# A change to a kernel

A Trainium2 kernel in raw Bass. Each change is traced through the code before it is run; then its result is given, and at the end why.

## The inputs

From the reference program:

~~~python
D_MODEL = 2048
BATCH = 1
SEQ = 128
DEPTH = 2
DEC_BATCH = 1
DEC_SEQ = 256
PAST_LEN = 128
GRID_W = 64
HEAD_DIM = 128
A_Q_HEADS = 8
A_KV_HEADS = 2
B_HEADS = 8
A_WIDTH = A_Q_HEADS * HEAD_DIM
A_KV_WIDTH = A_KV_HEADS * HEAD_DIM
B_WIDTH = B_HEADS * HEAD_DIM
L0_WIDTH = A_WIDTH + B_WIDTH
L0_IN = A_WIDTH + 2 * A_KV_WIDTH + 3 * B_WIDTH + L0_WIDTH
NA_WIN_H = 8
NA_WIN_W = 16
MLA_HEADS = 16
Q_LORA = 512
KV_LORA = 512
QK_NOPE = 128
QK_ROPE = 64
V_DIM = 128
L1_WIDTH = MLA_HEADS * V_DIM
L1_IN = Q_LORA + KV_LORA + QK_ROPE + L1_WIDTH
Q_BLOCK = 128
ROPE_THETA = 10000.0
EPS = 1e-6
NEG_INF = -1e30
kernel_name = 'hybrid_diffusion_prefix_step'
_drawn_inputs = setup_inputs
def setup_inputs(seed: int = 0) -> dict:
    key = jax.random.key(seed)
    ks = jax.random.split(key, 28)
    f32 = jnp.float32
    def nrm(k, shape, scale=1.0):
        return jax.random.normal(k, shape, f32) * scale
    def gain(k, n):
        return 1.0 + 0.05 * jax.random.normal(k, (n,), f32)
    D = D_MODEL
    return {
        'x_prompt': nrm(ks[0], (BATCH, SEQ, D)),
        'x_sample': nrm(ks[1], (DEC_BATCH, DEC_SEQ, D)),
        'cache_l0_a_k': nrm(ks[2], (DEC_BATCH, PAST_LEN, A_KV_HEADS, HEAD_DIM)),
        'cache_l0_a_v': nrm(ks[3], (DEC_BATCH, PAST_LEN, A_KV_HEADS, HEAD_DIM)),
        'cache_l0_b_k': nrm(ks[4], (DEC_BATCH, PAST_LEN, B_HEADS, HEAD_DIM)),
        'cache_l0_b_v': nrm(ks[5], (DEC_BATCH, PAST_LEN, B_HEADS, HEAD_DIM)),
        'cache_l1_ckv': nrm(ks[6], (DEC_BATCH, PAST_LEN, KV_LORA)),
        'cache_l1_krope': nrm(ks[7], (DEC_BATCH, PAST_LEN, QK_ROPE)),
        'c': nrm(ks[8], (DEC_BATCH, D)),
        'c_ctx': nrm(ks[9], (D,)),
        'l0_norm': gain(ks[10], D),
        'l0_ada_w': nrm(ks[11], (D, 3 * D), 0.5 * D ** -0.5),
        'l0_ada_b': nrm(ks[12], (3 * D,), 0.02),
        'l0_w_in': nrm(ks[13], (D, L0_IN), D ** -0.5),
        'l0_q_norm': gain(ks[14], HEAD_DIM),
        'l0_k_norm': gain(ks[15], HEAD_DIM),
        'l0_rpb': nrm(ks[16], (B_HEADS, 2 * NA_WIN_H - 1, 2 * NA_WIN_W - 1), 0.2),
        'l0_w_out': nrm(ks[17], (L0_WIDTH, D), L0_WIDTH ** -0.5),
        'l1_norm': gain(ks[18], D),
        'l1_ada_w': nrm(ks[19], (D, 3 * D), 0.5 * D ** -0.5),
        'l1_ada_b': nrm(ks[20], (3 * D,), 0.02),
        'l1_w_in': nrm(ks[21], (D, L1_IN), D ** -0.5),
        'l1_q_a_norm': gain(ks[22], Q_LORA),
        'l1_w_q_b': nrm(ks[23], (Q_LORA, MLA_HEADS * (QK_NOPE + QK_ROPE)), Q_LORA ** -0.5),
        'l1_kv_a_norm': gain(ks[24], KV_LORA),
        'l1_w_kv_b': nrm(ks[25], (KV_LORA, MLA_HEADS * (QK_NOPE + V_DIM)), KV_LORA ** -0.5),
        'l1_w_out': nrm(ks[26], (L1_WIDTH, D), L1_WIDTH ** -0.5),
        'final_norm': gain(ks[27], D),
    }
def setup_inputs(seed=0):
    import zlib
    import numpy as np
    out = dict(_drawn_inputs(seed))
    spreads = {}
    factors = {'cache_l0_a_k': 8.0,
     'cache_l0_a_v': 8.0,
     'cache_l0_b_k': 38.88,
     'cache_l0_b_v': 32.144,
     'cache_l1_ckv': 5.829,
     'cache_l1_krope': 8.0,
     'l0_q_norm': 8.0,
     'l0_rpb': 64.0,
     'l1_q_a_norm': 8.0,
     'l1_w_q_b': 2.676}
    for name, (base, spread) in spreads.items():
        noise = np.random.default_rng([zlib.crc32(name.encode()), seed]).standard_normal(out[name].shape)
        drawn = base * np.exp(spread * noise) if base else spread * noise
        out[name] = __import__('jax').numpy.asarray(drawn.astype(out[name].dtype))
    for name, factor in factors.items():
        out[name] = (out[name] * factor).astype(out[name].dtype)
    return out
~~~

## The kernel

This version passes the check below. Parts that the changes do not touch are left out, as marked.

~~~python
from contextlib import ExitStack
import numpy as np
import concourse.bass as bass
from concourse import mybir
F32 = mybir.dt.float32
F32R = mybir.dt.float32r
ALU = mybir.AluOpType
ACT = mybir.ActivationFunctionType
X = mybir.AxisListType.X
P = 128
D = 2048
KT = D // P
CH = 512
NT = 3
# ... lines 15 to 17 left out
GRID_W = 64
# ... lines 19 to 24 left out
SLOT = 1024
SPC = KT * CH // SLOT
KPS = SLOT // CH
RAW_RING, HI_RING, ADA_RING = 6, 3, 7
ADA_PAIRS = 5
# ... lines 30 to 36 stand in the diff
SC0 = HEAD ** -0.5
SC1 = (HEAD + ROPE) ** -0.5
GROUP = 4
LATENT = TOK - P
UNITS = GROUP * NT
# ... lines 42 to 45 left out
N_A, N_B, N_OUT, N_GATE, N_H = 2, 2, D // CH, D // CH, 4
EARLY = 12
LAST = 3
Y_CUT = D // 2
W_KV = 0
W_QA = W_KV + SPC
W_A = W_QA + SPC
W_B = W_A + N_A * 2 * SPC
W_O0 = W_B + (N_B * 4 - 1) * SPC
# ... lines 55 to 98 left out
RES_0, ROWS_0 = 1, 1
# ... lines 100 to 112 left out
def need(eng, sem, count):
    if count > 0:
        eng.wait_ge(sem, count)
# ... lines 116 to 122 left out
        self.before = Pair(index - 1) if index > 0 else None
# ... lines 124 to 135 left out
def build(nc, t_in, t_out):
    ctx = ExitStack()
    with ctx:
# ... lines 139 to 196 left out
        rows = sb("rows", [P, 6, CH])
# ... lines 198 to 230 left out
        gathered = sb("gathered", [P, 8])
        column = sb("column", [P, 33])
# ... lines 233 to 241 stand in the diff
        ada_flat = ada.rearrange("p r n -> p (r n)")
        ada_pair = [ada_flat[:, 2 * q * SLOT:2 * (q + 1) * SLOT] for q in range(3)]
# ... lines 244 to 251 left out
        AD = bank("ada_bank")
        S = [bank("scores0"), bank("scores1")]
        TB = bank("turned")
        OB = bank("attended")
        BX = [S[0], S[1], TB, OB]
        PAIR_BANKS = G + [AD]
        QUERY_BANKS = [G[0], G[1], AD, G[2]]
        QB = [S[0], S[1], OB]
# ... lines 260 to 268 left out
        v_in = [sem(f"v_in{i}") for i in range(V_RING)]; v_used = sem("v_used")
        gv_in = [sem(f"gv_in{i}") for i in range(V_RING)]; gv_used = sem("gv_used")
        column_set = sem("column_set"); summed = sem("summed")
        rows_free = sem("rows_free")
# ... lines 273 to 276 left out
        evac = sem("evac")
# ... lines 278 to 286 left out
        gate_done = sem("gate_done")
# ... lines 288 to 297 left out
        o_made = sem("o_made"); o_gated = sem("o_gated"); o_hi = sem("o_hi"); o_low = sem("o_low")
        grow_out = sem("grow_out"); gbc_in = sem("gbc_in"); res_in = sem("res_in")
        res_done = sem("res_done"); x1_out = sem("x1_out"); x1_last = [sem(f"x1_last{t}") for t in range(NT)]; y_left = sem("y_left"); y_right = sem("y_right"); gained = sem("gained")
        y_out = sem("y_out"); fn_in = sem("fn_in"); lc_in = sem("lc_in"); gain_in = sem("gain_in")
        x1_dram = nc.dram_tensor("x1_scratch", [P, NT, D], F32, kind="Internal").ap()
# ... lines 303 to 321 stand in the diff
        sums_at += [W_O0 + j for j in sorted(sums_in_out)]
        V_END = len(SUMS) * KT
# ... lines 324 to 358 left out
        def _(sp):
# ... lines 360 to 374 left out
            for e in range(1, SLICES):
                for half in range(2):
                    load_w(2 * e - 2 + half)
                    for q in range(2):
                        load_ada(SPC // 2 * e + 2 * half + q)
            load_w(W_A - 2)
            load_w(W_A - 1)
# ... lines 382 to 387 left out
            def load_spare():
                for n, place in enumerate(spare):
                    sp.dma_start(place, t_in["ada_all"][3 * HALVES + n]
# ... lines 391 to 398 stand in the diff
                at = 3 * HALVES + 2 * (KT - V_GATE + v % V_GATE) + v // V_GATE
                sp.dma_start(gate_ring[:, v % V_RING, :], t_in["ada_all"][at]).then_inc(gv_in[v % V_RING], 16)
            for w in range(W_A, W_A + 2):
                load_w(w)
            sp.wait_ge(ada_used, 2 * HALVES)
            in_order = list(visits)
            load_visit(visits[in_order[0]])
            for v in range(V_RING):
                load_sum(v)
            for w in range(W_A + 2, W_END):
                load_w(w)
                slot = w - RAW_RING
                if slot in in_order[:-1]:
                    load_visit(visits[in_order[in_order.index(slot) + 1]])
                for v in range(V_RING, V_END):
                    if sums_at[v - V_RING] == slot:
                        load_sum(v)
                if slot == W_O0 + 2 * SPC:
# ... lines 417 to 424 left out
            for t in range(NT):
# ... lines 426 to 430 left out
                sp.dma_start(out[:, Y_CUT:D], u[:, t, Y_CUT:D]).then_inc(y_out, 16)
            sp.wait_ge(y_out, 96)
        @block.tensor
        def _(pe):
# ... lines 435 to 467 left out
            def query_parts(w, m, n, bank_free):
                for at in range(SPC * HALF_BLOCKS * n // UNITS, SPC * HALF_BLOCKS * (n + 1) // UNITS):
# ... lines 470 to 473 left out
                    if k == 0 and b != 2:
                        pe.wait_ge(evac, m + min(b, NT - 1) + 1 - NT)
# ... lines 476 to 536 left out
            def ada_visit(slot):
                if slot not in visits:
                    return
                q = visits[slot]
                if q == 0:
                    need(pe, rows_free, ROWS_0)
                    need(pe, slice_copied, SLICES)
                for i in range(VISIT):
                    k, half = 2 * q + i // 2, i % 2
                    p = VISIT * q + i
                    landed(pe, p_in, p)
                    for gg in range(2):
# ... lines 549 to 560 stand in the diff
                if k == SHARED - 1:
                    last.then_inc(spare_used, 1)
            def add_partitions(bank_, half, sums):
                for gg in range(2):
                    g = 2 * half + gg
                    for v in range(2):
# ... lines 567 to 579 stand in the diff
                pe.wait_ge(x_free, X_QN)
                for half in range(2):
                    last = add_partitions(S[0], half, [[gate_acc[:, half, v, gg * CH:(gg + 1) * CH]
                                                        for gg in range(2)] for v in range(2)])
                last.then_inc(summed, 1)
            def ada_slice(e, visits):
                for v in visits:
                    if v == 0:
                        need(pe, slice_copied, e)
                    for half in range(2):
                        at = SPC * e + 2 * v + half
                        landed(pe, ada_in, at // 2)
                        slot = ada_pair[at // 2 % ADA_PAIRS][:, at % 2 * SLOT:(at % 2 + 1) * SLOT]
                        for kk in range(KPS):
                            k = 4 * v + 2 * half + kk
                            g = k % 4
                            last = pe.matmul(AD[32 * g:32 * g + 32, :], silu_c[:, k, :],
                                             slot[:, kk * CH:(kk + 1) * CH],
                                             start=(v == 0), stop=(v == 3), tile_position=(0, 32 * g))
                        last.then_inc(ada_used, 1)
            def gather_slice(e):
                need(pe, slice_copied, e + 1)
                need(pe, t_free, T_M + e)
                turn(TB, [rows[:, e % 2, b * P:(b + 1) * P] for b in range(4)]).then_inc(t_done, 1)
            def turn_tokens(k):
                if k >= len(QB):
                    before = k - len(QB)
# ... lines 607 to 632 left out
            def gate_slot(i, j):
# ... lines 634 to 636 left out
                for b in range(GROUP):
                    if j == 0:
                        pe.wait_ge(evac, M_G + i * GROUP + b - 3)
# ... lines 640 to 699 left out
            def first_chunks(e, c, tiles=range(NT)):
                if e == 0 and c == 1:
                    for half in range(2):
                        pe.wait_ge(x0_free[half], KT // 2)
# ... lines 704 to 719 left out
            for i in range(N_A):
# ... lines 721 to 741 left out
                for n in range(UNITS):
# ... lines 743 to 749 left out
                    for piece in (2 * n, 2 * n + 1) if i < N_A - 1 else ():
                        j = piece // NT
                        chunk_slot((W_A + SPC + j + i * (2 * SPC)), j, m + NT, tiles=[piece % NT])
                    if i == N_A - 1:
                        query_parts(W_A + SPC + i * (2 * SPC), m + NT, n, (rows_free, ROWS_0 + 1))
                    for j in beside(n):
                        ada_visit(W_A + SPC + j + i * (2 * SPC))
                attend_a(UNITS - 1)
            for i in range(N_B):
                w0, m = W_B + i * 4 * SPC, (M_B + i * M_B_PER)
                tau, n0 = (T_B + i * T_B_PER), (N_UB + i * UNITS)
                for j in range(3 * SPC):
                    if j == 3 * SPC - 1:
                        need(pe, t_free, tau + GROUP)
                        if i == N_B - 1:
                            pe.wait_ge(x_free, X_U0 + EARLY)
# ... lines 766 to 773 stand in the diff
                        need(pe, evac, m + NT)
                        pe.wait_ge(kc_in, 16 * (i + 1))
                        b = token_blocks(stage[1], h * P)
                        turn_in(tau + h, [b[0], kcache[:, h * P:(h + 1) * P], b[1], b[2]])
                    if i == N_B - 1 and early_u0(j):
# ... lines 779 to 787 left out
                for n in range(UNITS):
                    prob_turn(n0 + n, n % NT, tau + (GROUP + n))
                    if n + 2 < UNITS:
# ... lines 791 to 793 left out
                    if i == N_B - 1:
                        out_tile(X_U0, W_O0, M_O0, n)
                    else:
                        query_parts(w0 + 3 * SPC, m + (3 * NT), n, (evac, m))
                attend_b(UNITS - 1)
            finish_turned_chunk(X_U0, W_O0, M_O0, UNITS // NT, N_UH, T_H)
            for i in range(N_OUT - 1):
# ... lines 801 to 809 stand in the diff
            first_latent_chunk()
# ... lines 811 to 817 stand in the diff
                if k > 0:
                    pe.matmul(*low, start=False, stop=False)
                last = pe.matmul(AD[:, 0:TOK], kr_pair[:, k].rearrange("p s n -> p (s n)"), act_hi[:, k, :],
# ... lines 821 to 824 left out
            for i in range(N_GATE - 1):
                for j in range(SPC):
                    gate_slot(i, j)
                    if i == 0 and j == 0:
                        pe.wait_ge(evac, M_KR + 1)
# ... lines 830 to 836 stand in the diff
            for j in range(SPC):
                gate_slot(N_GATE - 1, j)
# ... lines 839 to 845 left out
            def rope_chunk(c):
# ... lines 847 to 849 left out
                for j in range(R_SLOTS):
# ... lines 851 to 853 left out
                    for t in range(NT):
                        if j == 0:
                            pe.wait_ge(evac, m + t + 1 - 4)
# ... lines 857 to 866 left out
            def turn_rope(index):
                c = index // 4
                pe.wait_ge(evac, M_R + (c + 1) * NT)
# ... lines 870 to 873 left out
            def pair_product(g, c):
# ... lines 875 to 880 left out
                pe.wait_ge(evac, g.m + c + 1 - 4)
# ... lines 882 to 949 left out
            def pair_attention(g, following):
                for t in range(NT):
# ... lines 952 to 960 left out
                    if following is None:
                        if t == 0:
                            pe.wait_ge(pair_low, PAIR_PRODUCTS * 2 * N_H - 1)
# ... lines 964 to 975 left out
                    if following is None:
                        if t == 0:
                            pe.wait_ge(pair_low, PAIR_PRODUCTS * 2 * N_H)
# ... lines 979 to 1003 left out
        def _(act):
# ... lines 1005 to 1039 left out
            def evacuate(m, w, outs, scale=1.0, banks=G):
                for t, out in enumerate(outs):
                    tile_done(m, w, t)
                    copy(out, banks[t][:], scale).then_inc(evac, 1)
            def copy_queries(m, w):
                for h in range(GROUP):
# ... lines 1046 to 1049 left out
                    copy(qT[:, h, :], QUERY_BANKS[h][:, 0:TOK]).then_inc(evac, 1)
            def evacuate_gate(m, w, col, tiles=range(NT), banks=G):
                for t in tiles:
                    tile_done(m, w, t)
                    copy(u[:, t, col:col + CH], banks[t][:], 0.5)
                    act.activation(stage[1][:, t, :], banks[t][:], ACT.Tanh, scale=0.5).then_inc(evac, 1)
# ... lines 1056 to 1074 left out
            def square_sums(rows_, sizes, at, width, before):
                for t, tile in enumerate(sizes):
                    if before + t > 0:
                        act.wait_ge(ss_ready, before + t)
# ... lines 1079 to 1088 left out
            def copy_slice(e):
                act.wait_ge(ada_used, SPC * (e + 1))
                need(act, t_done, T_M + e - 1)
                copy(rows[:, e % 2, :], AD[:]).then_inc(slice_copied, 1)
# ... lines 1093 to 1117 left out
            act.wait_ge(evac, NT)
# ... lines 1119 to 1122 left out
            for i in range(N_A):
                m, tau, n0 = (M_A + i * (2 * NT)), (T_A + i * T_A_PER), (N_UA + i * UNITS)
                for j in range(SPC):
# ... lines 1126 to 1133 left out
                    if j == 1:
# ... lines 1135 to 1138 left out
                        copy(k_group, v4[:, :, slice(i * HEAD, i * HEAD + HEAD)]).then_inc(group_copied, 1)
# ... lines 1140 to 1168 left out
            for i in range(N_B):
                m, tau = (M_B + i * M_B_PER), (T_B + i * T_B_PER)
                n0 = (N_UB + i * UNITS)
                for j in range(3 * SPC):
# ... lines 1173 to 1188 left out
                    if i == N_B - 1:
                        for k in early_u0(j):
                            turned_high(X_U0 + k, act_hi[:, k, :], TOK)
# ... lines 1192 to 1198 stand in the diff
                        evacuate_gate(m + (2 * NT), w_gate, i * CH + N_A * CH, [0, 1])
                    prob_copy(n0 + n, n % NT, tau + (GROUP + n))
                    if n + 2 < UNITS:
                        exponent(n0 + (n + 2), (n + 2) % NT, NEAR)
                    if n == 0:
                        evacuate_gate(m + (2 * NT), w_gate, i * CH + N_A * CH, [2])
                    for j in beside(n) if i < N_B - 1 else []:
# ... lines 1206 to 1209 left out
                    if i == N_B - 1 and n % NT == 1:
                        split_hi(W_O0 + 2 + n // NT)
            def chunk_squares(i, res, sums, tiles=range(NT)):
                cols = slice(i * CH, i * CH + CH)
# ... lines 1214 to 1245 left out
            act.wait_ge(v_used, V_END)
# ... lines 1247 to 1264 left out
            for c in range(2):
                for j in range(4 if c == 0 else 0, SPC):
                    if j == SPC - 1 and c == 0:
                        evacuate(M_QL, (W_QL + j), [stage[0][:, t, :] for t in range(NT)])
                    if j == SPC - 1 and c == 1:
                        act.wait_ge(vb_out, N_B * 16)
                        evacuate((M_QL + NT), (W_QL + SPC + j), [v4[:, kt, :] for kt in KEY_TILE])
                    split_hi(W_QL + c * SPC + j + 2)
            for t in range(NT):
                act.wait_ge(evac, M_QL + 1 + t)
# ... lines 1275 to 1277 left out
            copy(krot, AD[:, 0:TOK]).then_inc(evac, 1)
            split_hi(W_G + 1)
            for t in range(NT):
                act.wait_ge(evac, M_QL + NT + 1 + t)
                act.wait_ge(ss_ready, SS_LAT - 2 * NT + 1 + t)
                act.activation(stage[1][:, t, :], v4[:, KEY_TILE[t], :], ACT.Square,
                               accum_out=ss[:, NT + t:NT + t + 1]).then_inc(ss_ready, 1)
            for i in range(N_GATE):
# ... lines 1286 to 1292 stand in the diff
                            turned_high(X_CKV + j - 4, ckv_hi[:, j - 4, :], KEYS)
                    split_hi(W_G + i * SPC + j + 2)
                act.wait_ge(gate_done, (N_A + N_B) * NT + i * GROUP)
# ... lines 1296 to 1298 left out
                for b in range(GROUP):
# ... lines 1300 to 1306 left out
                    act.activation(gate_tanh[:, b, :], PAIR_BANKS[b][:, 0:TOK], ACT.Tanh, scale=0.5)\
                        .then_inc(evac, 1)
            turned_high(X_KR, kr_hi[:], KEYS)
            act.wait_ge(gate_done, (N_A + N_B) * NT + N_GATE * GROUP)
# ... lines 1311 to 1317 left out
            def rope_high(index):
                act.wait_ge(x_done, X_R + (index if index < 6 else 7) + 1)
                for h in range(2):
                    high, _, half = stack_halves(index, h)
                    copy(high, bank_of(X_R + index)[half, 0:TOK]).then_inc(rope_hi, 1)
            def pair_out(g, c):
# ... lines 1324 to 1330 left out
                if c < 2:
                    copy(qT[:, h + c, 0:P], bank_[:, 0:P], SC1)
                    copy(q_hi[:, h + c, P:TOK], bank_[:, P:TOK], SC1).then_inc(evac, 1)
                elif c < 4:
                    copy(kT[:, h + c - 2, 0:P], bank_[:, 0:P])
                    copy(k_hi[:, h + c - 2, P:KEYS], bank_[:, P:KEYS]).then_inc(evac, 1)
                elif c == 4:
                    copy(v4[:, 0, h * P:(h + 2) * P], bank_[:, 0:2 * P])
                    copy(v_hi[:, 1, h * P:(h + 2) * P], bank_[:, 2 * P:4 * P]).then_inc(evac, 1)
                else:
                    copy(v_hi[:, 2:4, h * P:(h + 2) * P],
                         bank_[:].rearrange("p (t d) -> p t d", t=2)).then_inc(evac, 1)
# ... lines 1343 to 1353 left out
            def turned_p_high(g, n):
                if n < 4:
                    need(act, o_made, 4 * (g.index - 1) + 3 + n % 2)
                if g.index == N_H and n == 2:
                    act.wait_ge(o_low, 2 * N_H)
# ... lines 1359 to 1364 left out
            def pair_attention(g, following):
                for t in range(NT):
# ... lines 1367 to 1373 left out
                    after, m = (g, n + 2) if t < NT - 1 else (following, 0)
# ... lines 1375 to 1405 left out
            def scale_left(t):
                act.wait_ge(rstd_ready, POW_Y + t + 1)
                act.wait_ge(gained, (N_OUT - 1) * NT)
                part = u[:, t, 0:Y_CUT]
                copy(part, part, rstd[:, t:t + 1]).then_inc(y_left, 1)
# ... lines 1411 to 1421 left out
        def _(dve):
# ... lines 1423 to 1461 left out
            def modulation(first, third, gain):
                for which in range(2):
                    x = first + which
                    dve.wait_ge(x_done, x + 1)
                    for v in range(2):
                        part = BX[x % 4][:].rearrange("p (j g q) -> p q g j", j=4, g=4)[:, v]
# ... lines 1468 to 1480 left out
            def modulation_slice(e):
                need(dve, t_done, T_M + e + 1)
                at = slice(KPS * e, KPS * (e + 1))
# ... lines 1484 to 1493 left out
            def add_rows(third_at, used, count):
                dve.wait_ge(used, count)
                dve.wait_ge(rows_in, 8 * 16)
                rows_at = rows[:, third_at, :]
                dve.tensor_tensor(rows_at, AD[:], rows_at, ALU.add).then_inc(rows_free, 1)
            def add_sums(third_at, part, bank_, count):
# ... lines 1500 to 1507 stand in the diff
                    return dve.tensor_scalar(out, slot, scalar, None, ALU.mult)
# ... lines 1509 to 1525 stand in the diff
                half, k = at // V_GATE, at % V_GATE
                landed(dve, gv_in, at)
                need(dve, gv_used, at)
                for v in range(2):
                    acc = gate_acc[:, half, v, :]
                    last = add_product(acc, gate_ring[:, at % V_RING, :], KT - V_GATE + k, v,
# ... lines 1532 to 1544 left out
            def token_sum(t, squares):
# ... lines 1546 to 1549 left out
                dve.tensor_scalar(ms[:, t:t + 1], total, 1.0 / D, EPS, ALU.mult, ALU.add).then_inc(ms_ready, 1)
            def last_residual(t, m, w_end):
# ... lines 1552 to 1555 left out
                dve.tensor_tensor(stage[0][:, t, :], G[t][:], gate_bc[:, min(t, 1), D - CH:D], ALU.mult)\
                    .then_inc(evac, 1)
                dve.wait_ge(evac, m + t + 1)
# ... lines 1559 to 1619 left out
            def finish_gate(m, gates, col, tiles=range(NT)):
                for t in tiles:
                    need(dve, evac, m + t + 1)
                    at = u[:, t, col:col + CH]
                    dve.scalar_tensor_tensor(out=at, in0=stage[1][:, t, :], scalar=1.0, in1=at,
                                             op0=ALU.add, op1=ALU.mult).then_inc(gate_done, 1)
                need(dve, gate_done, gates + tiles[-1] + 1)
            def finish_turned_gate(i):
                for b in range(GROUP):
                    at = gated[:, i * GROUP + b, :]
                    dve.wait_ge(evac, M_G + i * GROUP + b + 1)
                    dve.scalar_tensor_tensor(out=at, in0=gate_tanh[:, b, :], scalar=1.0, in1=at,
                                             op0=ALU.add, op1=ALU.mult).then_inc(gate_done, 1)
                dve.wait_ge(gate_done, (N_A + N_B) * NT + (i + 1) * GROUP)
# ... lines 1634 to 1639 left out
            def finish_turned_chunk(x, xh, w, first):
                split_lo(w + first + 2)
                for k in range(EARLY, KT):
# ... lines 1643 to 1648 stand in the diff
                own.add(dve.tensor_scalar(gain_q[:], gain_q[:], SC0, None, ALU.mult))
                for t in range(NT):
# ... lines 1651 to 1708 left out
            for half in range(2):
                dve.wait_ge(x0_free[half], KT // 2)
# ... lines 1711 to 1721 left out
            for i in range(N_A):
                m, tau, n0 = (M_A + i * (2 * NT)), (T_A + i * T_A_PER), (N_UA + i * UNITS)
                for j in range(SPC):
# ... lines 1725 to 1760 left out
                    if j in sums_in_a:
                        for v in range(2):
                            part_product(i * SPC + sums_in_a[j], v)
                for n in range(UNITS):
                    if n + 2 < UNITS:
# ... lines 1766 to 1770 left out
                    for j in beside(n):
                        split_lo(W_A + SPC + j + 2 + i * (2 * SPC))
                    part_product(i * SPC + 2 + n // 2, n % 2)
                output(n0 + (UNITS - 1), NT - 1, i * CH + (GROUP - 1) * P)
                if i == 0:
                    add_rows(2, p_used, P_END)
            for i in range(N_B):
                m, tau = (M_B + i * M_B_PER), (T_B + i * T_B_PER)
                n0, col = (N_UB + i * UNITS), (N_A + i) * CH
                if i == 0:
                    dve.wait_ge(o_done, n0)
# ... lines 1782 to 1789 stand in the diff
                        maximum(n0 + 1, 1, 0, True)
                    split_lo(W_B + i * 4 * SPC + j + 2)
                    if j in sums_in_b[i]:
                        for v in range(2):
                            part_product(sums_in_b[i][j], v)
                    if i == N_B - 1:
                        for k in early_u0(j):
                            low_block(X_U0, XH_U0, k)
                for n in range(UNITS):
                    if n + 2 < UNITS:
                        maximum(n0 + (n + 2), (n + 2) % NT, (n + 2) // NT, True)
                    if 1 <= n <= NT:
                        finish_gate(m + (2 * NT), ((N_A + i) * NT), col, [n - 1])
                    if n > 0:
                        output(n0 + (n - 1), (n - 1) % NT, col + (n - 1) // NT * P)
                    for j in beside(n) if i < N_B - 1 else []:
                        split_lo(W_B + (i * 4 + 3) * SPC + j + 2)
                    if i == 0 and n in sums_in_units:
                        part_product(sums_in_units[n], n % 2)
                    if i == N_B - 1 and n % NT == 2:
# ... lines 1810 to 1816 stand in the diff
            dve.wait_ge(res_in, 32)
            residual(0)
            for i in range(1, N_OUT - 1):
                for j in range(SPC):
                    split_lo(W_O0 + i * SPC + j + 2)
                    if SPC * i + j in sums_in_out:
                        for v in range(2):
                            part_product(sums_in_out[SPC * i + j], v)
                dve.wait_ge(evac, M_O0 + (i + 1) * NT)
                dve.wait_ge(res_in, 32 * (i + 1))
                residual(i * CH)
# ... lines 1828 to 1834 stand in the diff
            def trunk_sum(t):
                token_sum(t, SS_OUT0 + (N_OUT - 1) * NT)
# ... lines 1837 to 1841 left out
            first, rest = slice(0, D - CH), slice(D - CH, D)
# ... lines 1843 to 1916 left out
            for i in range(N_GATE - 1):
                for j in range(3 if i == 0 else 0, SPC):
# ... lines 1919 to 1925 stand in the diff
                if j < 4:
                    turned_low(X_QN + j, qn_hi[:, j, :], qn_lo[:, j, :], TOK, XH_QN + j)
# ... lines 1928 to 1932 left out
            def rope_low(index):
                for h in range(2):
                    high, low, half = stack_halves(index, h)
                    dve.wait_ge(rope_hi, 2 * index + h + 1)
                    last = dve.tensor_tensor(low, bank_of(X_R + index)[half, 0:TOK], high.bitcast(F32),
                                             ALU.subtract)
                last.then_inc(x_free, 1)
            for c in range(2):
                split_lo(W_R + c * R_SLOTS + 2)
                for t in range(1, NT):
                    dve.wait_ge(evac, M_R + c * NT + t + 1)
# ... lines 1944 to 1951 left out
            def pair_lower(g, c):
                at, bank_ = 2 * g.parity + c % 2, pair_bank(g.index, c)
                dve.wait_ge(evac, g.m + c + 1)
# ... lines 1955 to 1969 left out
            def scale(g, n):
                at = g.n + n
                part = prob[:, at % 3, 0:P if n < 2 else 3 * P]
# ... lines 1973 to 1975 left out
                dve.tensor_scalar(part, part, rinv[:, at % 4:at % 4 + 1], None, ALU.mult).then_inc(p_scaled, 1)
# ... lines 1977 to 1990 left out
            def out_low(g, h):
                head = 2 * g.index + h
                dve.wait_ge(o_hi, head + 1)
                dve.tensor_tensor(act_lo[:, head, :], gated[:, head, :], act_hi[:, head, :].bitcast(F32),
                                  ALU.subtract).then_inc(o_low, 1)
            def pair_attention(g, following):
                for t in range(NT):
# ... lines 1998 to 2018 left out
                    after, m = (g, n + 2) if t < NT - 1 else (following, 0)
# ... lines 2020 to 2057 left out
            dve.wait_ge(evac, M_O1 + NT)
# ... lines 2059 to 2081 left out
            def scale_middle(t):
                dve.wait_ge(rstd_ready, POW_Y + t + 1)
                part = u[:, t, Y_CUT:D - CH]
                dve.tensor_scalar(part, part, rstd[:, t:t + 1], None, ALU.mult).then_inc(y_right, 1)
            def scale_last(t):
                part = u[:, t, D - CH:D]
                dve.scalar_tensor_tensor(out=part, in0=part, scalar=rstd[:, t:t + 1], in1=fnorm[:, D - CH:D],
                                         op0=ALU.mult, op1=ALU.mult).then_inc(y_right, 1)
            for i in range(1, N_OUT - 1):
# ... lines 2091 to 2095 left out
                dve.wait_ge(evac, M_O1 + (i + 1) * NT)
# ... lines 2097 to 2119 left out
        def _(pool):
            def power(at, width):
                need(pool, ms_ready, at + 1)
                part = slice(0, width)
                pool.tensor_tensor(rstd[:, part], ms[:, part], mhalf[:, part], ALU.pow).then_inc(rstd_ready, 1)
# ... lines 2125 to 2132 left out
            pool.memset(rows[:, 2:6, :], 0.0).then_inc(rows_zero, 1)
# ... lines 2134 to 2154 left out
            for g in range(4):
# ... lines 2156 to 2158 left out
                pool.dma_start(rows[group, 3:6, :], bass.AP(b1.tensor, b1.offset + g * CH,
                                                            [[0, 2], [D, 3], [1, CH]])).then_inc(rows_in, 16)
# ... lines 2161 to 2168 left out
            for i in range(N_B):
                m, n0 = (M_B + i * M_B_PER), (N_UB + i * UNITS)
# ... lines 2171 to 2176 left out
                pool.dma_start(kcache[:], kc[:, slice(i * CH, i * CH + CH)]).then_inc(kc_in, 16)
                pool.dma_start(v4[:, 1, :], vc[:, slice(i * CH, i * CH + CH)]).then_inc(vc_in, 16)
# ... lines 2179 to 2183 left out
                    .then_inc(bias_ready, 1)
                need(pool, evac, m + NT)
# ... lines 2186 to 2193 stand in the diff
                pool.wait_ge(grow_out, 32 * (layer + 1))
# ... lines 2195 to 2201 stand in the diff
                pool.dma_start(stage[1][:, 0, :], t_in["x_prompt"][0][:, cols]).then_inc(res_in, 16)
                pool.dma_start(stage[1][:, 1:3, :],
# ... lines 2204 to 2214 left out
            pool.wait_ge(vb_out, N_B * 16)
            pool.dma_start(v4[:, 1, :], t_in["cache_l1_ckv"][0]).then_inc(lc_in, 16)
            pool.dma_start(krows[:, 1, 0, :], t_in["cache_l1_krope"][0]).then_inc(lc_in, 16)
            power(POW_LAT, 2 * NT)
# ... lines 2219 to 2225 stand in the diff
                pool.dma_start(stage[1], x1_dram[:, :, slice(i * CH, i * CH + CH)]).then_inc(res_in, 16)
            for t in range(NT):
                token_power(POW_Y, t)
            pool.wait_ge(side_out, 64)
            pool.wait_ge(kb_out, N_B * 16)
            pool.wait_ge(vb_out, N_B * 16)
# ... lines 2232 to 2235 left out
SS_OUT0 = (1 + 1 + N_A) * NT
SS_LAT = SS_OUT0 + N_OUT * NT + 2 * NT
def token_order():
    column, row = np.meshgrid(np.arange(GRID_W), np.arange(4), indexing="ij")
    token = row * GRID_W + column
    return np.concatenate([token[GRID_W // 2 - 1::-1].reshape(-1), token[GRID_W // 2:].reshape(-1)])
def slots(w, columns):
    out = []
    for c in columns:
        part = w[:, c:c + CH].reshape(KT // KPS, KPS, P, CH)
        out.append(part.transpose(0, 2, 1, 3).reshape(KT // KPS, P, SLOT))
    return out
def lay_out(x):
# ... lines 2249 to 2275 left out
    rows = np.stack([f["l0_ada_w"], f["l1_ada_w"]]).reshape(2, KT, P, 3, 2, SLOT)\
# ... lines 2277 to 2329 left out
~~~

## The check

Each version is built for the chip and then run in the instruction-level simulator with its race detector on. The run must end, and the outputs must be finite and agree with the reference within bounds. A version can fail by a data race, a semaphore race, a deadlock, NaN or inf, wrong values, a read of memory that it has not written, or a refusal by the build. The simulator fills memory that was never written with NaN and refuses most reads of bytes that still belong to an earlier tile. The race detector takes semaphore waits and drains, with what follows from them, as order. Queue order serves between TensorE's matmuls and transposes, except in the row-tile case below; on another engine it does not order a compute instruction's write after an earlier compute instruction's read, whatever the distance. It also counts as data races, when nothing orders them, two engines on one PSUM bank and 32-partition quadrant, reads included; two matmuls from different row tiles of one tiling mode into one bank and quadrant; and two Pool instructions in which different Q7 cores both read or both write the same 16 partitions, the cores being counted from each operand's start partition. A wait on an engine's compute instruction covers its earlier compute instructions. Most reads of SBUF or PSUM bytes last written under another tensor's name are refused, padding included.

## Change 1, to the kernel above

~~~diff
--- before.py
+++ after.py
@@ -30,7 +30,8 @@
 V_RING, P_RING = 3, 4
 SHARED = 2
 V_GATE = KT - SHARED
-SUMS = [(4, 0), (4, 1), (3, 0), (3, 1)]
+SUMS = [(4, 0), None, (4, 1), (3, 0), (3, 1)]
+VISITED = KT // 2
 SLICES = KT // KPS
 HALVES = 2 * KT
 EPS = 1e-6
@@ -233,9 +234,10 @@
         late_acc = sb("late_acc", [P, 2, CH], F32, at=late_at)
         bias_acc = sb("bias_acc", [P, 2, 2, CH], F32, at=bias_at)
         halves = ada.rearrange("p r (g n) -> p r g n", g=2)
-        early_of = [[rows[:, 0:2, :], u[:, 0:2, D - CH:D]], [halves[:, 0], halves[:, 1]],
-                    [halves[:, 2], halves[:, 3]], [halves[:, 2], halves[:, 3]]]
-        sums_of = early_of[:2] + [[rows[:, 0:2, :], late_acc[:]], [bias_acc[:, 0], bias_acc[:, 1]]]
+        gate_of = [[halves[:, 0], halves[:, 1]], [halves[:, 2], halves[:, 3]]]
+        scale_of = [[rows[:, 0:2, :], u[:, 0:2, D - CH:D]], [halves[:, 0], halves[:, 1]]]
+        early_shift = [halves[:, 2], halves[:, 3]]
+        shift_of = [[rows[:, 0:2, :], late_acc[:]], [bias_acc[:, 0], bias_acc[:, 1]]]
         spare_k = sb("spare_k", [P, 2, 2, CH], F32, at=kT_at)
         spare_q = sb("spare_q", [P, 2, CH], F32, at=qT_at)
         spare = [spare_k[:, 0], spare_k[:, 1], spare_q[:], v4[:, 2:4, :]]
@@ -303,19 +305,16 @@
         gate_dram = nc.dram_tensor("gate_scratch", [2, 2, D], F32, kind="Internal").ap()
         block = ctx.enter_context(nc.Block())
         VISIT = 4
-        visits = {W_A + 2 * q + 1: q for q in range(SPC)}
-        P_END = 2 * KT
+        visits = {W_A + 2 * q + 1: q for q in range(VISITED // 2)}
+        P_END = 2 * VISITED
         sums_in_a = {5: 0, 6: 1}
-        sums_in_b = [{j: KT + n for n, j in enumerate(j for j in range(2, 23) if j % 4 != 1)},
-                     {j: 2 * KT + 4 + n
-                      for n, j in enumerate((2, 3, 4, 5, 6, 7, 8, 9, 11, 13, 15, 16, 18, 19, 20, 22))}]
-        sums_in_units = {n: 2 * KT + (n - 2) // 2 for n in range(2, 10)}
-        sums_in_out = {SPC * i + j: 3 * KT + 4 + 6 * (i - 1) + n
-                       for i, places in ((1, (0, 1, 2, 4, 5, 6)), (2, (0, 1, 2, 4, 5)))
-                       for n, j in enumerate(places)}
-        sums_in_out = {at: v + 1 for at, v in sums_in_out.items()}
-        sums_in_out[UNITS // NT] = 3 * KT + 4
-        V_MOVED = [None, None, 3 * KT - 2, 3 * KT + 4]
+        sums_in_b = [{j: KT + n for n, j in enumerate(j for j in range(23) if j != 16)},
+                     {j: 2 * KT + 10 + n for n, j in enumerate(j for j in range(23) if j != 20)}]
+        sums_in_units = {n: 2 * KT + 6 + (n - 2) // 2 for n in range(2, 10)}
+        out_places = [SPC * i + j for i, places in ((0, range(UNITS // NT, SPC)), (1, (0, 1, 2, 4, 5, 6)),
+                                                    (2, (0, 1, 2, 4, 5, 6))) for j in places]
+        sums_in_out = {at: 4 * KT + n for n, at in enumerate(out_places)}
+        V_MOVED = 4 * KT - 2
         sums_at = [W_A + i * 2 * SPC + j for i in range(N_A) for j in (5, 6, 8, 9, 11, 12, 13, 15)]
         sums_at += [W_B + j for j in sums_in_b[0]] + [W_B + 3 * SPC + j for j in (2, 3, 5, 6)]
         sums_at += [W_B + 4 * SPC + j for j in sums_in_b[1]]
@@ -391,8 +390,12 @@
                                  .rearrange("p (g n) -> p g n", g=2)).then_inc(spare_in, 16)
             def load_sum(v):
                 need(sp, v_used, v + 1 - V_RING)
-                third, half = SUMS[v // KT]
-                at = (third - 2) * HALVES + 2 * (v % KT) + half
+                if SUMS[v // KT] is None:
+                    half, k = divmod(v % KT, KT - VISITED)
+                    at = 2 * (VISITED + k) + half
+                else:
+                    third, half = SUMS[v // KT]
+                    at = (third - 2) * HALVES + 2 * (v % KT) + half
                 sp.dma_start(v_ring[:, v % V_RING, :], t_in["ada_all"][at]).then_inc(v_in[v % V_RING], 16)
             def load_gate_sum(v):
                 need(sp, gv_used, v + 1 - V_RING)
@@ -549,12 +552,12 @@
                         g = 2 * half + gg
                         last = pe.matmul(AD[32 * g:32 * g + 32, :], silu_c[:, k, :],
                                          p_ring[:, p % P_RING, gg * CH:(gg + 1) * CH], start=(k == 0),
-                                         stop=(k == KT - 1), tile_position=(0, 32 * g))
+                                         stop=(k == VISITED - 1), tile_position=(0, 32 * g))
                     last.then_inc(p_used, 1)
             def spare_row(k):
                 pe.wait_ge(spare_in, 2 * SHARED * 16)
                 if k == 0:
-                    pe.wait_ge(rows_free, ROWS_0 + 3)
+                    pe.wait_ge(rows_free, ROWS_0 + 4)
                 for g in range(4):
                     last = pe.matmul(AD[32 * g:32 * g + 32, :], silu_c[:, k, :], spare[2 * k + g // 2][:, g % 2],
                                      start=(k == 0), stop=(k == SHARED - 1), tile_position=(0, 32 * g))
@@ -567,13 +570,12 @@
                         last = pe.matmul(bank_[32 * g:32 * g + 32, :], column[:, 1 - v:33 - v], sums[v][gg],
                                          start=(v == 0), stop=(v == 1), tile_position=(0, 32 * g))
                 return last
-            def third_sums(n):
+            def row_sums(sums_of, used, free):
                 pe.wait_ge(column_set, 1)
-                pe.wait_ge(v_used, 2 * KT * (n + 1))
-                need(pe, rows_free, ROWS_0 + 1 + n)
+                pe.wait_ge(v_used, used)
+                pe.wait_ge(rows_free, free)
                 for half in range(2):
-                    last = add_partitions(AD, half, [[a[:, gg, :] for gg in range(2)]
-                                                     for a in sums_of[2 * n + half]])
+                    last = add_partitions(AD, half, [[a[:, gg, :] for gg in range(2)] for a in sums_of[half]])
                 last.then_inc(summed, 1)
             def gate_sums():
                 pe.wait_ge(gv_used, 2 * V_GATE)
@@ -766,8 +768,12 @@
                         near_score(n0, 0, 0)
                         near_score(n0 + 1, 0, 1)
                     chunk_slot((w0 + j), j % SPC, m + (NT * (j // SPC)), depth=GROUP if j < SPC else NT)
-                    if i == 1 and j == 0:
-                        third_sums(0)
+                    if i == 0 and j == 16:
+                        pe.wait_ge(evac, m)
+                        row_sums(gate_of, 2 * KT, ROWS_0 + 1)
+                    if i == 1 and j == 6:
+                        pe.wait_ge(evac, m)
+                        row_sums(scale_of, 3 * KT, ROWS_0 + 2)
                     ada_visit(w0 + j)
                     if SPC + 1 <= j < SPC + 5:
                         h = j - SPC - 1
@@ -801,9 +807,9 @@
                 for j in range(SPC if i < N_OUT - 2 else SPC - LAST):
                     chunk_slot((W_O0 + SPC + j + i * SPC), j, (M_O0 + NT + i * NT))
                     if i == N_OUT - 2 and j == 0:
-                        third_sums(1)
+                        row_sums(shift_of, 5 * KT, ROWS_0 + 3)
                     if i == N_OUT - 2 and j == 2:
-                        pe.wait_ge(rows_free, ROWS_0 + 3)
+                        pe.wait_ge(rows_free, ROWS_0 + 4)
                         for which in range(2):
                             turn_out((X_MOD1 + which), [rows[:, 3 + which, b * P:(b + 1) * P] for b in range(4)])
             last_slots(W_QL, {SPC - 3: [0], SPC - 2: [1]})
@@ -811,7 +817,7 @@
             for j in range(SPC):
                 chunk_slot((W_QL + SPC + j), j, (M_QL + NT))
             w = W_KR
-            pe.wait_ge(rows_free, ROWS_0 + 4)
+            pe.wait_ge(rows_free, ROWS_0 + 5)
             need(pe, lo_ready, w + 1)
             for k in range(KT):
                 low = (AD[0:ROPE, 0:TOK], kr_pair[:, k, 0], act_lo[:, k, :])
@@ -830,7 +836,7 @@
                         turn_out(X_KROW, [krot[:, t * P:(t + 1) * P] for t in range(NT)])
                     if i == N_GATE - 2 and j == 6:
                         gate_sums()
-            pe.wait_ge(rows_free, ROWS_0 + 5)
+            pe.wait_ge(rows_free, ROWS_0 + 6)
             pe.wait_ge(qn_ready, N_A * NT + NT)
             pe.wait_ge(kvn_ready, 2)
             pe.wait_ge(lc_in, 32)
@@ -1192,7 +1198,7 @@
                 act.wait_ge(kb_out, 16 * (i + 1))
                 need(act, t_done, tau + GROUP)
                 if i == N_B - 1:
-                    act.wait_ge(rows_free, ROWS_0 + 2)
+                    act.wait_ge(rows_free, ROWS_0 + 3)
                 w_gate = w
                 for n in range(UNITS):
                     if n == 0:
@@ -1286,7 +1292,7 @@
                 for j in range(SPC if i < N_GATE - 1 else SPC - 1):
                     if i == N_GATE - 1:
                         if j == 0:
-                            act.wait_ge(rows_free, ROWS_0 + 5)
+                            act.wait_ge(rows_free, ROWS_0 + 6)
                         if j < 4:
                             turned_high(X_QN + j, qn_hi[:, j, :], TOK)
                         else:
@@ -1500,8 +1506,6 @@
                 dve.wait_ge(summed, count)
                 rows_at = rows[part, third_at, :]
                 dve.tensor_tensor(rows_at, bank_[part, :], rows_at, ALU.add).then_inc(rows_free, 1)
-            def add_third(n):
-                add_sums(SUMS[2 * n][0], slice(None), AD, n + 1)
             def add_product(out, slot, k, v, before):
                 scalar = silu_c[:, k, v:v + 1]
                 if before is None:
@@ -1509,17 +1513,25 @@
                 return dve.scalar_tensor_tensor(out=out, in0=slot, scalar=scalar, in1=before,
                                                 op0=ALU.mult, op1=ALU.add)
             def part_product(at, v):
-                part, k = at // KT, at % KT
+                part, k, row = at // KT, at % KT, at % KT
                 slot = v_ring[:, at % V_RING, :].rearrange("p (g n) -> p g n", g=2)
-                moved = V_MOVED[part]
-                out = sums_of[part][v] if moved is None or at >= moved else early_of[part][v]
-                before = early_of[part][v] if moved is None or at <= moved else out
+                if part == 1:
+                    half, k = divmod(k, KT - VISITED)
+                    row = VISITED + k
+                    before = out = gate_of[half][v]
+                elif part in (0, 2):
+                    before = out = scale_of[part // 2][v]
+                elif part == 3:
+                    out = early_shift[v] if at < V_MOVED else shift_of[0][v]
+                    before = early_shift[v] if at <= V_MOVED else out
+                else:
+                    before = out = shift_of[1][v]
                 if v == 0:
                     landed(dve, v_in, at)
                     need(dve, v_used, at)
-                    if at == V_MOVED[2]:
+                    if at == V_MOVED:
                         need(dve, t_done, T_B + T_B_PER + GROUP)
-                last = add_product(out, slot, k, v, None if k == 0 else before)
+                last = add_product(out, slot, row, v, None if k == 0 else before)
                 if v == 1:
                     last.then_inc(v_used, 1)
             def gate_product(at):
@@ -1643,6 +1655,8 @@
                     low_block(x, xh, k)
                 for j in range(first + 1, SPC):
                     split_lo(w + j + 2)
+                    for v in range(2):
+                        part_product(sums_in_out[j], v)
             def key_norms():
                 dve.wait_ge(ss_ready, 2 * NT)
                 dve.wait_ge(const_in, CONSTS * 16)
@@ -1782,8 +1796,10 @@
                     own.add(dve.memset(prob[:, :, NEAR:3 * P], 0.0))
                     own.sync()
                 for j in range(3 * SPC):
-                    if i == 1 and j == 1:
-                        add_third(0)
+                    if i == 0 and j == 17:
+                        add_sums(2, slice(None), AD, 1)
+                    if i == 1 and j == 8:
+                        add_sums(4, slice(None), AD, 2)
                     if j == 3 * SPC - 1:
                         dve.wait_ge(bias_ready, i + 1)
                         maximum(n0, 0, 0, True)
@@ -1810,7 +1826,7 @@
                         split_lo(W_O0 + 2 + n // NT)
                 output(n0 + (UNITS - 1), NT - 1, col + (GROUP - 1) * P)
             for v in range(2):
-                part_product(V_MOVED[3], v)
+                part_product(sums_in_out[UNITS // NT], v)
             finish_turned_chunk(X_U0, XH_U0, W_O0, UNITS // NT)
             dve.wait_ge(evac, M_O0 + NT)
             dve.wait_ge(gbc_in, 32)
@@ -1828,7 +1844,7 @@
             for j in range(SPC - 2):
                 split_lo(W_QL - SPC + j + 2)
                 if j == 1:
-                    add_third(1)
+                    add_sums(3, slice(None), AD, 3)
                 if j == 3:
                     modulation(X_MOD1, 3, 3)
             dve.wait_ge(res_in, 32 * N_OUT)
@@ -1919,7 +1935,7 @@
                     split_lo(W_G + j + 2 + i * SPC)
                     gate_products(W_G + j + i * SPC)
                     if i == N_GATE - 2 and j == 7:
-                        add_sums(5, slice(None), S[0], 3)
+                        add_sums(5, slice(None), S[0], 4)
                 finish_turned_gate(i)
             done = N_GATE - 1
             for j in range(SPC):
@@ -2186,8 +2202,8 @@
                 pool.dma_start(kb[:, slice(i * CH, i * CH + CH)], stage[1][:, 0, :]).then_inc(kb_out, 16)
                 need(pool, evac, m + 2 * NT)
                 pool.dma_start(vb[:, slice(i * CH, i * CH + CH)], v4[:, 0, :]).then_inc(vb_out, 16)
-            def gate_rows(layer, third, after):
-                pool.wait_ge(rows_free, ROWS_0 + 1 + 4 * layer)
+            def gate_rows(layer, third, free, after):
+                pool.wait_ge(rows_free, free)
                 for v in range(2):
                     pool.dma_start(gate_dram[layer, v].rearrange("(g n) -> g n", g=4),
                                    rows[v:v + 97:32, third, :]).then_inc(grow_out, 16)
@@ -2195,7 +2211,8 @@
                 pool.wait_ge(*after)
                 for v in range(2):
                     to_all(gate_bc[:, v, :], gate_dram[layer, v], gbc_in)
-            gate_rows(0, 2, (v_used, V_MOVED[3] + 1))
+            gate_rows(0, 2, ROWS_0 + 3, (v_used, V_MOVED + 1))
+            pool.wait_ge(gate_done, (N_A + N_B) * NT)
             for i in range(N_OUT):
                 need(pool, res_done, (RES_0 + i * NT))
                 cols = slice(i * CH, i * CH + CH)
@@ -2219,7 +2236,7 @@
             pool.wait_ge(kvn_ready, 2)
             pool.dma_start(t_out["ckv"][0], v4[:, 0, :]).then_inc(side_out, 16)
             pool.dma_start(t_out["krope"][0], krows[:, 0, 0, :]).then_inc(side_out, 16)
-            gate_rows(1, 5, (o_low, 2 * 2 * N_H))
+            gate_rows(1, 5, ROWS_0 + 6, (o_low, 2 * 2 * N_H))
             to_all(fnorm[:], t_in["final_norm"], fn_in)
             for i in range(N_OUT):
                 need(pool, res_done, (RES_0 + (N_OUT + i) * NT))
~~~

### Trace

1. Hunks in order.
- Constants: `SUMS` has 5 entries with `None` second; `VISITED = 8`.
- Accumulators: `gate_of` is halves 0 to 3, `scale_of` is rows 0:2 + u tail and halves 0, 1; `early_shift` is halves 2, 3; `shift_of` is rows 0:2 + `late_acc` and `bias_acc`.
- Schedule: visits are cut to 4, `P_END` is 16, the sum tables are new and `V_MOVED` is 62.
- SP `load_sum`: index for the `None` part.
- PE `ada_visit`: stop at k=7. `spare_row` waits ROWS_0+4.
- PE `third_sums` becomes `row_sums`, on bank AD, with `summed`.
- PE calls: B0 j=16, B1 j=6, output chunk 3 j=0. Later `rows_free` waits go up by one on PE and ACT.
- DVE: `part_product` remapped; `finish_turned_chunk` gains products; `add_sums` at B0 j=17, B1 j=8 and W_QL-8 j=1; the one on `S[0]` takes count 4.
- Pool: `gate_rows` thresholds change, with an added `gate_done` wait before the residual loads.

2. Is every sum produced once? A gives 0..15 (per i: 0, 1 and 2..7). `sums_in_b[0]` skips j=16, has 22 entries and gives 16..37. Units n=2..9 give 38+(n-2)//2 = 38..41. `sums_in_b[1]` skips j=20 and gives 42..63. `out_places` is 4,5,6,7, then 8,9,10,12,13,14, then 16,17,18,20,21,22: 16 entries, 64..79. V_END is 5*16 = 80. `sums_at` has 16+22+4+22+16 = 80 entries in rising slot order. DVE consumes 64 before `finish_turned_chunk`, 65..67 at j=5,6,7 inside it, then 68..79. The counts agree.

3. Are the weights right? Visits q=0..3 cover k=2q+i//2 = 0..7, `P_END` 16. Part 1, v=16: divmod(0,8) = (0,0), at=16, k=8 half 0. v=24: (1,0), at=17, k=8 half 1. v=31: (1,7), at=31. DVE uses `row = VISITED + k` for `silu_c` and `None if k == 0`, so halves 2, 3 start fresh at v=24. Part 2 is third 4 half 1 into `scale_of[1]`, part 3 third 3 half 0, part 4 third 3 half 1. Each matches its `SUMS` entry. Row 2 gets visits plus `row_sums(gate_of)`, both added to the preset row, so no k is missed or doubled.

4. The move at 62: out is `shift_of[0][v]`, before is `early_shift[v]`. At 63 `at <= V_MOVED` is false, so before is out. Right. `late_acc` is first written there, after `need(dve, t_done, T_B + T_B_PER + GROUP)`, which waits for the i=1 key turns; sum 62 falls at B1 j=21, after the turns at j=9..12. `bias_acc` starts at v=64 with before None, so both halves are written before the read.

5. Reuse of halves. Sum 32 overwrites halves[:,0] and [:,1], which PE reads in the gate sums. Sum 32 is n=16 of the list, at j=17. DVE first runs `add_sums(2, slice(None), AD, 1)`, waiting `summed` 1, set by the last matmul. Closed. Part 3 overwrites halves 2, 3 from B1 j=6, later still. Rows 0:2 get the moved shift at j=21, after `add_sums(4, ..., 2)` at j=8 waited for the scale matmuls. The u tail is rewritten by ACT `evacuate_gate` at column 3*CH in B1, behind `rows_free` ROWS_0+3.

6. `rows_free` sequence: 1, visits 2, gate 3, scale 4, shift 5, spare 6, last gate 7. With ROWS_0=1, the waits read: gate sums +1 (2), scale +2 (3), shift +3 (4), turn_out and spare +4 (5), `W_KR` +5 (6), after the gate +6 (7). `summed` runs 1, 2, 3, 4, matching the four DVE counts. No wait is off by one.

7. Does AD collide with the queries? `QUERY_BANKS[2]` is AD. Before gate sums PE has `pe.wait_ge(evac, m)`, so the A-phase query copy is done; before the scale sums the same with i=1's m. The reverse direction: query parts in B0 units use `(evac, m)`, already met, and say nothing of `add_sums(2)` reading AD. Is that a race? DVE issues that add at j=17 before `split_lo(W_B + 19)`. PE must consume slot 19 before the units, and the visible form of that wait is `need(pe, lo_ready, w + 1)`; a wait on a DVE instruction covers earlier ones. The body of `chunk_slot` is left out, but it must read that split half. The order holds if it waits as the visible product does.

8. Deadlock at gate sums: PE at j=16 waits `v_used` 32. Sum 31 is at DVE j=15, after `split_lo` of slot 17, which needs only older ring slots. Its load comes at sums_at[28] = W_B+12. DVE j=17 waits `summed` 1 after PE slot 16, whose low half was made at j=14. Scale: `v_used` 48 is sum 47 at j=5, DVE waits at j=8, and slot 6's low half came at j=4. Shift: `v_used` 80 is sum 79 at chunk 2 j=6, ahead of PE chunk 3 j=0. SP: load 66 at the slot of sum 63 waits `v_used` 64; load 67 at W_O0+4 waits 65, which DVE gives before finishing the chunk. No cycle.

9. Same-engine hazards: each product waits `need(dve, v_used, at)` with v=0, so the in-place accumulate follows the previous sum. v=1 touches another buffer. Product 64 writes `bias_acc` over the bias area. Its own wait covers DVE only up to sum 63, before the units. The `maximum` reads come later, but `output` for the last unit depends on attention results that depend on those maxima, so a later DVE wait orders them. The body of `output` is left out.

10. Pool. `gate_rows(0, 2, ROWS_0 + 3, (v_used, 63))`: row 2 is complete at `rows_free` 3, so 4 is enough, and it also means PE has read halves 0, 1. `v_used` 63 means sum 62 has read halves 2, 3. The broadcast can therefore begin in B1 near j=21, earlier than before, when the wait fell after the B units. Where `gate_bc` lies is left out. Its size, 2*2048*4 = 16 KiB, equals halves 0 to 3, and both waits fit that place. If it lay over attention buffers the earlier start would be a race; no printed line shows so.

11. The earlier release also lets x_prompt into `stage[1]`, where ACT leaves the tanh and DVE reads it in `finish_gate`. `pool.wait_ge(gate_done, (N_A + N_B) * NT)` is 12, the last of those reads, n=3 of B1. The `kb` DMA from `stage[1]` was already waited by ACT through `kb_out` before the tanh. Closed. Layer 1 keeps the `o_low` wait.

12. Operands: [P,2,CH] views on both sides and a [P,1] scalar on DVE are legal. The matmuls write 32-partition column tiles of AD with start on v=0, so the zero region is one quadrant each, as the Trainium skill's PSUM page states, and the four groups do not clear one another.

13. Weighing. No counted wait, index or buffer turn fails. The riskiest new access is the early broadcast into `gate_bc`, closed by `(v_used, V_MOVED + 1)` together with ROWS_0+3 if it shares the halves; next is AD under the B0 queries, closed through `split_lo` order. The forecast is a pass, with the remaining doubt on left-out addresses.

Verdict before the run: it passes the check (chance of passing: 79 in 100).

### Result

The version passed the check. It also gave the right result on a Trainium2 chip.

## Why change 1 passed

A near version failed with a data race:

~~~text
RaceCondition: Single-core race (core 0)
WRITE(st_69) without proper synchronization with prior op WRITE(st_69) that updates res_in to 16, but this WRITE only waited on res_in >= 0. The prior op is SDMA packets on SWDGE queue 0 (qPoolDynamic) engines 0,1,2,3,4,5,6,7,8,9,10,11,12,13,14,15 (#33 on engine 0).
Prior Instruction I-13482 :  PL DMACopy wait:S[res_done]>=1 out=[dt.float32@st_69_set+1536:[[3072, 128], [1, 512]]] in=[dt.float32@in_x_prompt_set:[[2048, 128], [1, 512]]] queue=qPoolDynamic mode=Copy oob_is_err=True cce_op=AluOpType.bypass single_packet=False ant_dge_precooked=False  update:S[res_in]+=16
[cut]
~~~

From that version to this one:

~~~diff
--- before.py
+++ after.py
@@ -2213,4 +2213,5 @@
                     to_all(gate_bc[:, v, :], gate_dram[layer, v], gbc_in)
             gate_rows(0, 2, ROWS_0 + 3, (v_used, V_MOVED + 1))
+            pool.wait_ge(gate_done, (N_A + N_B) * NT)
             for i in range(N_OUT):
                 need(pool, res_done, (RES_0 + i * NT))
~~~

The place most easily broken is the first residual load, `pool.dma_start(stage[1][:, 0, :], t_in["x_prompt"][0][:, cols])`. Its destination `stage[1]` also receives ACT's tanh in `evacuate_gate` during the B1 units, which DVE reads in `finish_gate`.

The old kernel held Pool with `gate_rows(0, 2, (v_used, V_MOVED[3] + 1))`, a wait for 53. Sum 52 ran only after the last B1 `output`, so every gate had been read. In the new version `V_MOVED` is 62, and sum 62 is taken at B1 j=21, before the units. `rows_free` ROWS_0+3 comes at j=8 and `res_done` needs only 1. None of these waits covers the tanh any more.

The added `pool.wait_ge(gate_done, (N_A + N_B) * NT)` asks for 12, the last of B1's three `finish_gate` steps, after which nothing of the gate uses `stage[1]`.

The near version lacks only that line. Its message names I-13482, which waits for `S[res_done]>=1` and loads `in_x_prompt_set` into `st_69_set+1536`. A later write of `st_69` waited only on `res_in >= 0`. The message does not name that writer's engine; it is likely ACT's tanh. The rule, from the message and the stated check, is that two writes of the same bytes, one by a DMA and one by an engine, need an order from semaphore waits or drains, with what follows from them.

The trace in hindsight. The forecast was right. Step 11 decided it: it saw that the earlier release lets x_prompt into `stage[1]`, and closed it with `gate_done` 12, the read at n=3 of B1. Step 13 ranked the `gate_bc` broadcast and AD above this load, though the near run shows the load was the sharp risk. Step 7 rested on the left-out body of `chunk_slot`, step 9 on that of `output`, and step 10 on the unseen address of `gate_bc`. The checker's pass settles these three for the simulator, and the chip run gave the right result.

To carry over. When a counter that a queue waits for is moved to an earlier point, list every later DMA on that queue that the old wait also held back. For each reused buffer, find a wait that covers its last write and last read.
